# Inverse Hyena transform moved from plain fp32 matmuls to split float32r products, with new staging, semaphores and SBUF placement

A Trainium2 kernel in raw Bass, reviewed for correctness before it was run.

## The reference

~~~python
import math
import jax, jax.numpy as jnp
from jax import lax
import numpy as np
D_MODEL = 2048
BATCH = 1
SEQ = 256
DEPTH = 1
D_MIX = D_MODEL
CONF_WIDTH = D_MIX // 2
HYENA_WIDTH = D_MIX - CONF_WIDTH
CONF_KERNEL = 31
SHORT_KERNEL = 3
HYENA_ORDER = 2
HYENA_EMB = 33
HYENA_FILTER_ORDER = 64
HYENA_INNER_MLPS = 2
HYENA_FAST_DECAY = 0.3
HYENA_SLOW_DECAY = 1.5
HYENA_TARGET = 1e-2
N_MEM = 256
XATTN_HEADS = 4
XATTN_HEAD_DIM = D_MODEL // XATTN_HEADS
D_FF = 5632
FFN_KERNEL = 3
EPS = 1e-6
IN_COLS = 2 * CONF_WIDTH + (HYENA_ORDER + 1) * HYENA_WIDTH
kernel_name = "hybrid_conformer_hyena_encoder_block"
F32 = jnp.float32
def rms_norm(x, g):
    xf = x.astype(F32)
    y = xf * lax.rsqrt(jnp.mean(xf * xf, axis=-1, keepdims=True) + EPS)
    return (y * g.astype(F32)).astype(x.dtype)
def layer_norm(x, g, b):
    xf = x.astype(F32)
    xc = xf - jnp.mean(xf, axis=-1, keepdims=True)
    y = xc * lax.rsqrt(jnp.mean(xc * xc, axis=-1, keepdims=True) + EPS)
    return (y * g.astype(F32) + b.astype(F32)).astype(x.dtype)
def depthwise_conv_centred(u, w, b):
    pad = w.shape[0] // 2
    y = lax.conv_general_dilated(
        u, w[:, None, :].astype(u.dtype), window_strides=(1,), padding=[(pad, pad)],
        dimension_numbers=("NWC", "WIO", "NWC"), feature_group_count=u.shape[-1])
    return y + b.astype(u.dtype)
def conformer_conv_group(p, dw_w, dw_b, ln_g, ln_b):
    a, gate = jnp.split(p, 2, axis=-1)
    u = a * jax.nn.sigmoid(gate)
    u = depthwise_conv_centred(u, dw_w, dw_b)
    u = layer_norm(u, ln_g, ln_b)
    return jax.nn.silu(u)
def hyena_position_features(length):
    t = jnp.linspace(0.0, 1.0, length, dtype=F32)[:, None]
    w = 2.0 * math.pi * jnp.arange(length, dtype=F32)[:, None] / length
    bands = (HYENA_EMB - 1) // 2
    f = jnp.linspace(1e-4, bands - 1, bands, dtype=F32)[None, :]
    z = jnp.concatenate([t, jnp.cos(f * w), -jnp.sin(f * w)], axis=-1)
    return t, z
def hyena_filters(length, w1, b1, w_inner, b_inner, w_filt, sin_freq):
    t, z = hyena_position_features(length)
    freq = sin_freq.astype(F32)
    h = jnp.sin(freq * (z @ w1.astype(F32) + b1.astype(F32)))
    for i in range(HYENA_INNER_MLPS):
        h = jnp.sin(freq * (h @ w_inner[i].astype(F32) + b_inner[i].astype(F32)))
    h = (h @ w_filt.astype(F32)).reshape(length, HYENA_ORDER, 2, HYENA_WIDTH)
    max_decay = math.log(HYENA_TARGET) / HYENA_FAST_DECAY
    min_decay = math.log(HYENA_TARGET) / HYENA_SLOW_DECAY
    deltas = jnp.abs(jnp.linspace(min_decay, max_decay, HYENA_WIDTH, dtype=F32))
    h = h * jnp.exp(-t[:, :, None, None] * deltas)
    k_fwd = h[:, :, 0]
    k_bwd = h[:, :, 1]
    k2 = jnp.concatenate(
        [k_fwd, jnp.zeros((1, HYENA_ORDER, HYENA_WIDTH), F32), k_bwd[: length - 1][::-1]], axis=0)
    return k2 * lax.rsqrt(jnp.sum(k2 * k2, axis=0, keepdims=True) + EPS)
def fft_conv_two_sided(u, k2, skip):
    length = u.shape[1]
    uf = jnp.fft.rfft(u.astype(F32), n=2 * length, axis=1)
    kf = jnp.fft.rfft(k2, n=2 * length, axis=0)
    y = jnp.fft.irfft(uf * kf[None], n=2 * length, axis=1)[:, :length]
    return (y + u.astype(F32) * skip.astype(F32)).astype(u.dtype)
def hyena_group(p, short_w, short_b, k2, skip):
    uc = depthwise_conv_centred(p, short_w, short_b)
    chunks = jnp.split(uc, HYENA_ORDER + 1, axis=-1)
    z = chunks[0]
    for o in range(HYENA_ORDER):
        z = chunks[o + 1] * fft_conv_two_sided(z, k2[:, o], skip[o])
    return z
def cross_attention(h, m, w_q, w_k, w_v, w_o):
    b, s, _ = h.shape
    n_mem = m.shape[1]
    q = (h @ w_q).reshape(b, s, XATTN_HEADS, XATTN_HEAD_DIM)
    k = (m @ w_k).reshape(b, n_mem, XATTN_HEADS, XATTN_HEAD_DIM)
    v = (m @ w_v).reshape(b, n_mem, XATTN_HEADS, XATTN_HEAD_DIM)
    scores = jnp.einsum("bshd,bmhd->bhsm", q, k).astype(F32) * (XATTN_HEAD_DIM ** -0.5)
    probs = jax.nn.softmax(scores, axis=-1).astype(v.dtype)
    o = jnp.einsum("bhsm,bmhd->bshd", probs, v).reshape(b, s, D_MODEL)
    return o @ w_o
def conv_glu_ffn(h, w_up, dw_w, dw_b, w_down):
    gate, val = jnp.split(h @ w_up, 2, axis=-1)
    gate = depthwise_conv_centred(gate, dw_w, dw_b)
    return (jax.nn.silu(gate) * val) @ w_down
def setup_inputs(seed: int = 0) -> dict:
    key = jax.random.key(seed)
    ks = iter(jax.random.split(key, 40))
    def nrm(shape, scale):
        return jax.random.normal(next(ks), shape, F32) * scale
    def gain(shape):
        return 1.0 + nrm(shape, 0.02)
    L = DEPTH
    return {
        "x": nrm((BATCH, SEQ, D_MODEL), 1.0),
        "mem": nrm((BATCH, N_MEM, D_MODEL), 1.0),
        "g_mix": gain((L, D_MODEL)),
        "w_in": nrm((L, D_MODEL, IN_COLS), D_MODEL ** -0.5),
        "conf_dw_w": nrm((L, CONF_KERNEL, CONF_WIDTH), CONF_KERNEL ** -0.5),
        "conf_dw_b": nrm((L, CONF_WIDTH), 0.02),
        "conf_ln_g": gain((L, CONF_WIDTH)),
        "conf_ln_b": nrm((L, CONF_WIDTH), 0.02),
        "hyena_short_w": nrm((L, SHORT_KERNEL, (HYENA_ORDER + 1) * HYENA_WIDTH), SHORT_KERNEL ** -0.5),
        "hyena_short_b": nrm((L, (HYENA_ORDER + 1) * HYENA_WIDTH), 0.02),
        "hyena_w1": nrm((L, HYENA_EMB, HYENA_FILTER_ORDER), HYENA_EMB ** -0.5),
        "hyena_b1": nrm((L, HYENA_FILTER_ORDER), 0.02),
        "hyena_w_inner": nrm((L, HYENA_INNER_MLPS, HYENA_FILTER_ORDER, HYENA_FILTER_ORDER), HYENA_FILTER_ORDER ** -0.5),
        "hyena_b_inner": nrm((L, HYENA_INNER_MLPS, HYENA_FILTER_ORDER), 0.02),
        "hyena_w_filt": nrm((L, HYENA_FILTER_ORDER, HYENA_ORDER * 2 * HYENA_WIDTH), HYENA_FILTER_ORDER ** -0.5),
        "hyena_sin_freq": gain((L, HYENA_FILTER_ORDER)),
        "hyena_skip": nrm((L, HYENA_ORDER, HYENA_WIDTH), 0.1),
        "w_out": nrm((L, D_MIX, D_MODEL), D_MIX ** -0.5),
        "g_xattn": gain((L, D_MODEL)),
        "g_mem": gain((L, D_MODEL)),
        "w_q": nrm((L, D_MODEL, D_MODEL), D_MODEL ** -0.5),
        "w_k": nrm((L, D_MODEL, D_MODEL), D_MODEL ** -0.5),
        "w_v": nrm((L, D_MODEL, D_MODEL), D_MODEL ** -0.5),
        "w_o": nrm((L, D_MODEL, D_MODEL), D_MODEL ** -0.5),
        "g_ffn": gain((L, D_MODEL)),
        "w_ffn_up": nrm((L, D_MODEL, 2 * D_FF), D_MODEL ** -0.5),
        "ffn_dw_w": nrm((L, FFN_KERNEL, D_FF), FFN_KERNEL ** -0.5),
        "ffn_dw_b": nrm((L, D_FF), 0.02),
        "w_ffn_down": nrm((L, D_FF, D_MODEL), D_FF ** -0.5),
        "g_final": gain((D_MODEL,)),
    }
def reference(x, mem, g_mix, w_in, conf_dw_w, conf_dw_b, conf_ln_g, conf_ln_b,
              hyena_short_w, hyena_short_b, hyena_w1, hyena_b1, hyena_w_inner, hyena_b_inner,
              hyena_w_filt, hyena_sin_freq, hyena_skip, w_out, g_xattn, g_mem,
              w_q, w_k, w_v, w_o, g_ffn, w_ffn_up, ffn_dw_w, ffn_dw_b, w_ffn_down, g_final):
    length = x.shape[1]
    for l in range(DEPTH):
        p = rms_norm(x, g_mix[l]) @ w_in[l]
        p_conf = p[..., : 2 * CONF_WIDTH]
        p_hyena = p[..., 2 * CONF_WIDTH:]
        y_conf = conformer_conv_group(p_conf, conf_dw_w[l], conf_dw_b[l], conf_ln_g[l], conf_ln_b[l])
        k2 = hyena_filters(length, hyena_w1[l], hyena_b1[l], hyena_w_inner[l], hyena_b_inner[l],
                           hyena_w_filt[l], hyena_sin_freq[l])
        y_hyena = hyena_group(p_hyena, hyena_short_w[l], hyena_short_b[l], k2, hyena_skip[l])
        x = x + jnp.concatenate([y_conf, y_hyena], axis=-1) @ w_out[l]
        x = x + cross_attention(rms_norm(x, g_xattn[l]), rms_norm(mem, g_mem[l]),
                                w_q[l], w_k[l], w_v[l], w_o[l])
        x = x + conv_glu_ffn(rms_norm(x, g_ffn[l]), w_ffn_up[l], ffn_dw_w[l], ffn_dw_b[l], w_ffn_down[l])
    return rms_norm(x, g_final)
_drawn_inputs = setup_inputs
def setup_inputs(seed=0):
    import zlib
    import numpy as np
    out = dict(_drawn_inputs(seed))
    spreads = {}
    factors = {'g_mix': 2.69,
     'conf_dw_b': 3.758,
     'conf_ln_g': 6.101,
     'conf_ln_b': 7.475,
     'g_xattn': 8.0,
     'g_mem': 8.0,
     'g_ffn': 12.79,
     'ffn_dw_b': 18.062,
     'g_final': 8.136}
    for name, (base, spread) in spreads.items():
        noise = np.random.default_rng([zlib.crc32(name.encode()), seed]).standard_normal(out[name].shape)
        drawn = base * np.exp(spread * noise) if base else spread * noise
        out[name] = __import__('jax').numpy.asarray(drawn.astype(out[name].dtype))
    for name, factor in factors.items():
        out[name] = (out[name] * factor).astype(out[name].dtype)
    return out
~~~

## The kernel before

This version passed the check below.

Parts that the change does not touch are left out, as marked.

~~~python
from contextlib import ExitStack
import concourse.bass as bass
import numpy as np
from concourse import mybir
F32 = mybir.dt.float32
F32R = mybir.dt.float32r
ALU = mybir.AluOpType
ACT = mybir.ActivationFunctionType
AX_X = mybir.AxisListType.X
P = 128
S = 256
D = 2048
KT = D // P
HALF = 512
CONF = 1024
HY = 1024
TAPS = 31
HEADS = 4
FF = 5632
SLABS = FF // 512
RING = 4
MLP = 64
FEATURES = 33
EPS = 1e-6
SM_SCALE = float(D // HEADS) ** -0.5
PANELS = 30
SLOTS = 2 * PANELS
CONF_PANELS = [("gate", 0), ("value", 0), ("gate", 1), ("value", 1)]
HYENA_PANELS = [(0, 0), (1, 0), (0, 1), (1, 1), (2, 0), (2, 1)]
K0, V0, OUT0, Q0, O0 = 10, 14, 18, 22, 26
COL = {}
# ... lines 32 to 38 left out
PARAM_COLS = _at
SIDE = [("mlp0", "R"), ("mlp1", "R"), ("mlp2", "R"), ("stats0", "L"),
# ... lines 41 to 51 left out
SHORT = ((11, 0), (12, 1), (14, 0), (16, 0), (18, 0), (20, 0))
SPEC_IM = ((4, 1), (7, 1), (10, 1), (13, 2))
TURNS = ((12, 1), (13, 1), (15, 1), (17, 1))
SCORES = ((46, 2), (48, 2), (50, 2), (52, 1))
SOFTMAX = ((46, 3), (48, 3), (50, 3), (52, 2))
TURN_PROBS = ((47, 1), (49, 1), (51, 1), (52, 3))
ATTEND = ((47, 3), (49, 3), (51, 3), (53, 0))
FIRST_TAPS = ([(s, j) for s in (15, 17, 19) for j in (0, 2)]
# ... lines 60 to 71 left out
SIDE_AT, SIDE_FREE_END = side_counts()
# ... lines 73 to 78 left out
def block_program(nc, x_t, mem_t, params, w_in, w1, w_inner, w_filt, skip, w_out, w_q, w_k, w_v,
                  w_o, w_up, w_down, filter_dft, dft, idft, decay, features, out):
    KB = 1024
# ... lines 82 to 84 left out
    with ExitStack() as ctx:
        def sem(name):
            return ctx.enter_context(nc.semaphore(name))
# ... lines 88 to 102 left out
        folded = at("folded", 94, [P, 4, HALF])
        mem_x = at("mem_x", 86, [P, KT, S])
        keys_hi = at("keys_hi", 86, [P, KT, S], F32R)
        keys_lo = at("keys_lo", 102, [P, KT, S], F32R)
        values_hi = [at(f"values_hi{h}", 118 + 8 * h, [P, 2, HALF], F32R) for h in range(HEADS)]
        values_lo = [at(f"values_lo{h}", 122 + 8 * h, [P, 2, HALF], F32R) for h in range(HEADS)]
        spec = [at("spec_first", 102, [P, 2, 5, HALF]), at("spec_second", 122, [P, 2, 5, HALF])]
        filter_dft_raw = at("filter_dft_raw", 112, [P, 2, 640])
        filter_dft_hi = at("filter_dft_hi", 142, [P, 2, 640], F32R)
        filter_dft_lo = at("filter_dft_lo", 147, [P, 2, 640], F32R)
        folded_lo = at("folded_lo", 94, [P, 4, HALF], F32R)
        folded_hi = [at(f"folded_hi{f}", 132, [P, 4, HALF], F32R) for f in range(3)]
        folded_hi.append(at("folded_hi3", 184, [P, 4, HALF], F32R))
        k_squares = [at(f"k_squares{f}", 132 if f < 3 else 184, [P, 4, HALF]) for f in range(4)]
        dft_sb = at("dft_sb", 142, [P, 2, 512])
        idft_sb = at("idft_sb", 146, [P, 4, S])
        u = at("u", 152, [P, 8, S])
        conf = at("conf", 160, [P, 8, S])
        v_t = at("v_t", 168, [P, 2, 2, HALF])
        x1_t = at("x1_t", 176, [P, 2, 2, HALF])
        x2 = at("x2", 184, [P, 8, S])
        decay_sb = at("decay_sb", 184, [P, 4, HALF])
        spectrum = at("spectrum", 192, [P, 4, HALF])
        sigm = at("sigm", 192, [P, 4, S])
        skip_sb = at("skip_sb", 196, [P, HALF])
        k_norm = at("k_norm", 198, [P, HALF])
        w_filt_sb = at("w_filt_sb", 200, [P, 2, HALF])
        w_filt_hi = at("w_filt_hi", 176, [P, 2, HALF], F32R)
        w_filt_lo = at("w_filt_lo", 180, [MLP, 2, HALF], F32R)
        cross = at("cross", 200, [P, 2, HALF])
        turned = at("turned", 200, [P, 4, S])
        proj = at("proj", 192, [P, 4, S])
        squares_x = at("squares_x", 168, [P, 4, 4, S])
        sum_x = at("sum_x", 206.5, [P, S])
        tapped = at("tapped", 206.5, [P, S])
        squares_m = at("squares_m", 196, [P, 1, 4, S])
        sum_m = at("sum_m", 204, [P, S])
        inv_mem = at("inv_mem", 205, [P, S])
        feat = at("feat", 102, [FEATURES, S])
# ... lines 142 to 167 left out
        stream = ctx.enter_context(nc.psum_tensor("stream", [P, 4, 2, S], F32))
        side = ctx.enter_context(nc.psum_tensor("side", [P, 4, 512], F32))
# ... lines 170 to 182 left out
        x_again_landed = sem("x_again_landed")
        out_written = sem("out_written")
        zeroed, ident_made, made = sem("zeroed"), sem("ident_made"), sem("made")
        angle_step, sin_done = sem("angle_step"), sem("sin_done")
        squared, fold_step, folded_in = sem("squared"), sem("fold_step"), sem("folded_in")
        rms_ready, mem_scaled = sem("rms_ready"), sem("mem_scaled")
        a_hi_done, a_ready = sem("a_hi_done"), sem("a_ready")
        k_squared, k_summed, k_norm_ready = sem("k_squared"), sem("k_summed"), sem("k_norm_ready")
        k_folded, spec_done = sem("k_folded"), sem("spec_done")
        hidden_hi_done, hidden_lo_done = sem("hidden_hi_done"), sem("hidden_lo_done")
        w_filt_hi_done, w_filt_split = sem("w_filt_hi_done"), sem("w_filt_split")
        filter_dft_hi_done, filter_dft_split = sem("filter_dft_hi_done"), sem("filter_dft_split")
        folded_hi_done, folded_split = sem("folded_hi_done"), sem("folded_split")
        short_center, short_left, short_done = sem("short_center"), sem("short_left"), sem("short_done")
        product_step, product_done = sem("product_step"), sem("product_done")
        sigmoid_done, glu_gate_ready = sem("sigmoid_done"), sem("glu_gate_ready")
        mean_summed, squares_summed = sem("mean_summed"), sem("squares_summed")
        conf_center = sem("conf_center")
        conf_taps, tap_product, conf_taps_pool = sem("conf_taps"), sem("tap_product"), sem("conf_taps_pool")
        conf_squared, ln_step, conf_done = sem("conf_squared"), sem("ln_step"), sem("conf_done")
        memory_hi_done, q_hi_done, q_split, prob_t_hi_done = (
            sem("memory_hi_done"), sem("q_hi_done"), sem("q_split"), sem("prob_t_hi_done"))
        peak_done, shift_done = sem("peak_done"), sem("shift_done")
        inv_total_done, prob_ready, o_hi_done = sem("inv_total_done"), sem("prob_ready"), sem("o_hi_done")
        ffn_par_ready, gate_center, gate_left = sem("ffn_par_ready"), sem("gate_center"), sem("gate_left")
        gate_done, silu_done, silu_scaled = sem("gate_done"), sem("silu_done"), sem("silu_scaled")
        h_hi_done, h_ready = sem("h_hi_done"), sem("h_ready")
        down_full, down_added = sem("down_full"), sem("down_added")
        final_squares_used, y_gained, last_gained, y_done, y_done_pool = (
            sem("final_squares_used"), sem("y_gained"), sem("last_gained"), sem("y_done"), sem("y_done_pool"))
        block = ctx.enter_context(nc.Block())
# ... lines 214 to 223 left out
        A_PHASE = [0, 1, 3, 4]
        A_NEXT = [0, K0, OUT0, Q0, O0]
# ... lines 226 to 233 left out
        def _(sp):
# ... lines 235 to 246 left out
            def load_piece(p, source):
                slot = p % RING
                sp.dma_start(raw[:, slot, :].rearrange("p (k n) -> p k n", k=2),
                             source).then_inc(raw_landed[slot], 16)
            sp.dma_start(feat[:, :], features).then_inc(mlp_landed, 16)
            sp.dma_start(w1_sb[:, :], w1).then_inc(mlp_landed, 16)
            sp.dma_start(par[:, :], params).then_inc(params_landed, 16)
            for s in range(SLOTS):
                f = (s - 1) // 3
                if s and (s - 1) % 3 == 0 and f < 4:
                    if f:
                        sp.wait_ge(w_filt_split, f)
                    half, order = f // 2, f % 2
                    w = w_filt.rearrange("k (o d c) -> k o d c", o=2, d=2)
# ... lines 261 to 263 left out
                if s in (2, 7):
                    if s == 7:
                        sp.wait_ge(side_free["R"], emptied("taps1", "R"))
                    sp.dma_start(decay_sb[:, :, :], decay[s // 7]).then_inc(decay_landed, 16)
                if s and (s - 1) % 3 == 2 and f < 4:
                    if f:
                        sp.wait_ge(spec_done, f)
                    half, order = f // 2, f % 2
                    sp.dma_start(skip_sb[:, :], skip[order:order + 1, half * HALF:(half + 1) * HALF]
                                 .to_broadcast([P, HALF])).then_inc(skip_landed, 16)
                if s == 3:
                    sp.dma_start(filter_dft_raw[:, :, :], filter_dft).then_inc(filter_dft_landed, 16)
                if s == 15:
                    sp.wait_ge(side_full["L"], filled("spec_im3", "L"))
                    sp.dma_start(dft_sb[:, :, :], dft).then_inc(dft_landed, 16)
                    sp.dma_start(idft_sb[:, :, :], idft).then_inc(dft_landed, 16)
                if s == 38:
                    sp.wait_ge(a_ready, 12)
                    sp.dma_start(x[:, :, :], x_t).then_inc(x_again_landed, 16)
                for p in range(4 * s, 4 * s + 4):
                    if s == 0:
                        sp.dma_start(x_first[:, 4 * p:4 * p + 4, :], x_t[:, 4 * p:4 * p + 4, :]).then_inc(x_landed[p], 16)
                    if p >= RING:
                        sp.wait_ge(lo_done, p - RING + 1)
                    if s == 15:
                        g = p % 4
                        sp.dma_start(mem_x[:, 4 * g:4 * g + 4, :], mem_t[:, 4 * g:4 * g + 4, :]).then_inc(mem_landed[g], 16)
                    w, c0 = panel_source(p // 8)
                    load_piece(p, rows(w, (p % 8) * 256, c0))
                    if p == 0:
                        sp.dma_start(w_inner_sb[:, 0:2, :], w_inner.rearrange("l k n -> k l n")).then_inc(w_inner_landed, 16)
                        sp.dma_start(w_inner_sb[:, 2, :], w_inner[1]).then_inc(w_inner_landed, 16)
            with sp.Fori(0, SLABS) as i:
                for j in range(16):
                    sp.wait_ge(lo_done, i * 16 + (FFN_PIECE0 + j - RING + 1))
                    load_piece(j, rows(w_up, (j % 8) * 256, i * HALF + (j // 8) * FF))
            with sp.Fori(0, SLABS) as g:
                for j in range(8):
                    sp.wait_ge(lo_done, g * 8 + (DOWN_PIECE0 + j - RING + 1))
                    load_piece(j, rows(w_down, g * 512 + (j % 2) * 256, (j // 2) * HALF))
            for g in (1, 2, 3, 0):
                if g == 0:
                    sp.wait_ge(y_done_pool, 1)
                else:
                    sp.wait_ge(y_done, g)
                sp.dma_start(out[:, 4 * g:4 * g + 4, :], y_out[:, 4 * g:4 * g + 4, :]).then_inc(out_written, 16)
            sp.wait_ge(out_written, 64)
        @block.gpsimd
        def _(pool):
# ... lines 313 to 327 left out
            def fold_squares(n, g):
# ... lines 329 to 336 left out
                else:
                    add(sq[:, 0, :], sq[:, 0, :], sq[:, 1, :])
                    pool.wait_ge(folded_in, 4 * n + g)
                    add(total_sq[:, :], total_sq[:, :], sq[:, 0, :], folded_in)
            def sum_filter(f):
# ... lines 342 to 399 left out
        def _(pe):
            def products(out_, wh, wl, ah, al, start, stop, shared):
                pe.matmul(out_, wh, ah, start=start, stop=False, skip_group_check=shared)
                pe.matmul(out_, wh, al, start=False, stop=False, skip_group_check=shared)
# ... lines 404 to 422 left out
            def piece(banks, slot, j, swapped, act_hi, act_lo, kt, first, last):
                if swapped:
                    for m in range(2):
# ... lines 426 to 432 left out
                        if last and m == 0:
                            mm.then_inc(stream_full[banks], 1)
                    mm.then_inc(piece_used, 1)
                    return
                for t in range(4):
# ... lines 438 to 443 left out
                    if last and t == 1:
                        mm.then_inc(stream_full[banks], 1)
                mm.then_inc(piece_used, 1)
            def claim(name, pairs):
                for b in pairs:
                    if before(name, b):
                        pe.wait_ge(side_free[b], before(name, b))
            def statistics(n):
                b = norm_phase(n)[5]
                claim(f"stats{n}", b)
                pe.wait_ge(folded_in, 4 * n + 4)
                pe.matmul(pair(b)[:, 0, 0:S], ones[:, :], norm_phase(n)[4][:, :],
                          start=True, stop=True).then_inc(side_full[b], 1)
# ... lines 457 to 468 left out
            def filter_taps(f):
# ... lines 470 to 473 left out
                for d in range(2):
                    for t in range(2):
                        h = bass.ds(1 - d + t * P, P)
                        pe.matmul(side[:, 2 * d + t, :], hidden_hl[:, h], w_filt_hi[:, d, :], start=True, stop=False)
                        mm = pe.matmul(side[:, 2 * d + t, :], hidden_hl[0:MLP, h], w_filt_lo[:, d, :], start=False, stop=True)
                    mm.then_inc(side_full["LR"[d]], 1)
            def filter_energy(f):
                claim(f"energy{f}", "L")
# ... lines 482 to 497 left out
                spectrum_tile(f, 2, 2, 0)
                spectrum_tile(f, 3, 3, 1).then_inc(side_full["R"], 1)
            def filter_spectrum_im(f):
                claim(f"spec_im{f}", "L")
                spectrum_tile(f, 0, 4, 1).then_inc(side_full["L"], 1)
            def turn(e):
                claim(f"turn{e}", "L")
                pe.wait_ge(short_done, 2 * (e + 1))
                for t in range(2):
                    for c in range(4):
                        mm = pe.transpose(side[:, t, bass.ts(c, P)], turned[:, c, bass.ts(t, P)], ident[:, :])
                mm.then_inc(side_full["L"], 1)
            def transform(c):
                claim(f"dft{c}", "LR")
                if c == 0:
                    pe.wait_ge(dft_landed, 32)
                order, half = c // 2, c % 2
                if order == 0:
                    pe.wait_ge(side_free["L"], emptied(f"turn{2 * half}", "L"))
                else:
                    pe.wait_ge(side_free["L"], emptied(f"idft{half}", "L"))
                source = (v_t, x1_t)[order]
                for j in range(4):
                    for k in range(2):
                        mm = pe.matmul(side[:, j, :], dft_sb[:, k, bass.ts(j, P)], source[:, half, k, :],
                                       start=(k == 0), stop=(k == 1))
                    if j % 2:
                        mm.then_inc(side_full["LR"[j // 2]], 1)
            def transform_back(c):
                claim(f"idft{c}", "L")
                pe.wait_ge(product_done, 2 * (c + 1))
                if c < 2:
                    for t in range(2):
                        for k in range(4):
                            mm = pe.matmul(side[:, t, :], idft_sb[:, k, bass.ts(t, P)], spectrum[:, k, :],
                                           start=(k == 0), stop=(k == 3))
                else:
                    for t in range(4):
                        for k in range(4):
                            mm = pe.matmul(side[:, t // 2, bass.ts(t % 2, S)], spectrum[:, k, bass.ts(t, P)],
                                           idft_sb[:, k, :], start=(k == 0), stop=(k == 3))
                mm.then_inc(side_full["L"], 1)
            def channel_sum(name, summed):
                claim(name, "R")
                pe.wait_ge(summed, 1)
                pe.matmul(side[:, 2, 0:S], ones[:, :], u[:, 0, :], start=True, stop=True).then_inc(side_full["R"], 1)
            def scores(h):
                claim(f"scores{h}", "R")
                pe.wait_ge(q_split, h + 1)
                for t in range(2):
                    for k in range(4):
                        q_ = bass.ts(t, P)
                        mm = products(side[:, 2, bass.ts(t, S)], q_hi[:, k, q_], q_lo[:, k, q_],
                                      keys_hi[:, 4 * h + k, :], keys_lo[:, 4 * h + k, :], k == 0, k == 3, False)
                mm.then_inc(side_full["R"], 1)
            def turn_probs(h):
                claim(f"turn_p{h}", "L")
                pe.wait_ge(prob_ready, h + 1)
                for m in range(2):
                    for t in range(2):
                        mm = pe.transpose(side[:, 0, bass.ds(m * S + t * P, P)], prob[:, t, bass.ts(m, P)], ident[:, :])
                mm.then_inc(side_full["L"], 1)
            def attend(h):
                claim(f"pv{h}", "L")
                for t in range(4):
                    for m in range(2):
                        v = bass.ts(t, P)
                        mm = products(side[:, t // 2, bass.ts(t % 2, S)], values_hi[h][:, m, v], values_lo[h][:, m, v],
                                      prob_t_hi[:, m, :], prob_t_lo[:, m, :], m == 0, m == 1, False)
                mm.then_inc(side_full["L"], 1)
            def side_product(s, j):
                if (s, j) == (0, 0):
# ... lines 570 to 626 left out
            def down_group(g, first, last):
                for j in range(8):
# ... lines 629 to 637 left out
                    for t in range(4):
# ... lines 639 to 646 left out
                        if last and half == 1 and t == 1:
                            mm.then_inc(down_full, 1)
                    mm.then_inc(piece_used, 1)
            pe.wait_ge(h_ready, SLABS - 1)
            down_group(0, True, False)
# ... lines 652 to 674 left out
        def _(act):
# ... lines 676 to 703 left out
            def mix_hi(g):
                act.wait_ge(piece_used, group_free(2, g))
                source = conf[:, 4 * g:4 * g + 4, :] if g < 2 else x2[:, 4 * g - 8:4 * g - 4, :]
                act.activation(a_hi[:, 4 * g:4 * g + 4, :], source, ACT.Copy).then_inc(a_hi_done, 4)
            def column(name, i):
                return par[:, COL[name] + i:COL[name] + i + 1]
# ... lines 710 to 720 left out
            def evacuate_turned(e):
                part, half = HYENA_PANELS[e]
                act.wait_ge(side_full["L"], filled(f"turn{e}", "L"))
                act.activation((v_t, x1_t)[part][:, half, :, :], pair("L"), ACT.Copy).then_inc(side_free["L"], 1)
            def filter_square(f):
                act.wait_ge(side_free["R"], emptied(f"taps{f}", "R"))
# ... lines 727 to 748 left out
            def evacuate_probs(h):
                act.wait_ge(side_full["L"], filled(f"turn_p{h}", "L"))
                act.activation(prob_t_hi[:, :, :], side[:, 0, :].rearrange("p (a b) -> p a b", a=2),
                               ACT.Copy).then_inc(prob_t_hi_done, 1)
            def split_head(h):
                act.wait_ge(side_full["L"], filled(f"pv{h}", "L"))
                act.activation(b_hi[:, 4 * h:4 * h + 4, :], pair("L").rearrange("p a (t s) -> p (a t) s", t=2),
                               ACT.Copy).then_inc(o_hi_done, 1)
            def sine(layer):
                act.wait_ge(angle_step, 5 * (layer + 1))
                n = P if layer == 2 else MLP
                act.activation(hidden[0:n, layer % 2, 1:S + 1], angle[0:n, :], ACT.Sin).then_inc(sin_done, 1)
                if layer == 2:
                    act.wait_ge(sin_done, 3)
                    act.activation(hidden_hl[:, :], hidden[:, 0, 0:S + 1], ACT.Copy).then_inc(hidden_hi_done, 1)
            def filter_weights_hi(f):
                act.wait_ge(w_filt_landed, 32 * (f + 1))
                if f == 0:
                    act.wait_ge(folded_in, 4)
                else:
                    act.wait_ge(side_full["R"], filled(f"taps{f - 1}", "R"))
                act.activation(w_filt_hi[:, :, :], w_filt_sb[:, :, :], ACT.Copy).then_inc(w_filt_hi_done, 1)
            def filter_folded_hi(f):
                act.wait_ge(side_full["L"], filled(f"energy{f}", "L"))
                act.wait_ge(k_folded, 2 * f + 2)
                act.activation(folded_hi[f][:, :, :], folded[:, :, :], ACT.Copy).then_inc(folded_hi_done, 1)
            act.wait_ge(made, 3)
            act.activation(warm[:, 0:1], eps[:, :], ACT.Sin)
# ... lines 777 to 785 left out
            for s in range(SLOTS):
                for j in range(4):
# ... lines 788 to 793 left out
                        i = s // 4
                        for b in range(2):
                            act.wait_ge(stream_free[b], i + 1)
                        act.activation(sigm[:, :, :], sigm[:, :, :], ACT.Sigmoid).then_inc(sigmoid_done, 1)
                    if (s, j) == (2, 2):
                        act.wait_ge(filter_dft_landed, 16)
                        act.activation(filter_dft_hi[:, :, :], filter_dft_raw[:, :, :], ACT.Copy).then_inc(filter_dft_hi_done, 1)
                    if j == 1 and s in (1, 4, 7, 10):
                        filter_weights_hi(s // 3)
                    if j == 3 and s in (2, 5, 8, 11):
                        filter_root(s // 3)
                    if j == 0 and s in (3, 6, 9, 12):
                        filter_folded_hi(s // 3 - 1)
                    if j == 1 and s in (4, 8):
                        conf_centers(s // 4 - 1)
                    if (s, j) in TURNS:
                        evacuate_turned(TURNS.index((s, j)))
                    if (s, j) in SHORT:
                        short_centers(SHORT.index((s, j)))
                    if s in (15, 16) and j == 1:
                        if s == 15:
                            act.wait_ge(spec_done, 4)
                        square(1, 2 * s - 30)
                    if s in (18, 19) and j in (1, 3):
                        g = 2 * (s - 18) + j // 2
                        act.wait_ge(mem_scaled, g + 1)
                        gain_hi(1, g)
                    if (s, j) == (34, 0):
                        for t in range(8):
                            if t % 4 == 0:
                                act.wait_ge(ln_step, 2 + t // 4)
# ... lines 825 to 866 left out
                if s in (45, 47, 49, 51):
                    h = (s - 45) // 2
                    for b in range(2):
                        act.wait_ge(stream_free[((Q0 + h) % 2) * 2 + b], (Q0 + h) // 2 + 1)
                    act.activation(q_hi[:, :, :], q[:, :, :], ACT.Copy).then_inc(q_hi_done, 1)
            def up_slab(i, first):
                for j in range(4, 20):
                    act.wait_ge(raw_landed[j % RING], i * 64 + 16 * ((FFN_PIECE0 + j) // RING + 1))
                    act.wait_ge(piece_used, i * 16 + (FFN_PIECE0 + j - RING + 1))
                    act.activation(w_hi[:, j % RING, :], raw[:, j % RING, :], ACT.Copy).then_inc(hi_done, 1)
                    if first and j == 10:
                        rms_root(3)
# ... lines 879 to 890 left out
                act.wait_ge(stream_free[3], i + (PANELS // 2 + 1))
                act.activation(h_hi[:, bass.ds(i * 4, 4), :], hv[:, :, :], ACT.Copy).then_inc(h_hi_done, 1)
            up_slab(0, True)
            with act.Fori(1, SLABS) as i:
                up_slab(i, False)
            def split_down(g, first, last):
                for j in range(first, last):
                    act.wait_ge(raw_landed[j % RING], g * 32 + 16 * ((DOWN_PIECE0 + j) // RING + 1))
                    act.wait_ge(piece_used, g * 8 + (DOWN_PIECE0 + j - RING + 1))
                    act.activation(w_hi[:, j % RING, :], raw[:, j % RING, :], ACT.Copy).then_inc(hi_done, 1)
            with act.Fori(0, SLABS - 1) as g:
                split_down(g, 4, 12)
# ... lines 903 to 923 left out
        def _(dve):
# ... lines 925 to 935 left out
            def split_piece(p):
                dve.wait_ge(hi_done, p + 1)
                dve.tensor_tensor(w_lo[:, p % RING, :], raw[:, p % RING, :],
                                  w_hi[:, p % RING, :].bitcast(F32), ALU.subtract).then_inc(lo_done, 1)
            def rms_inverse(n):
                b = norm_phase(n)[5]
# ... lines 942 to 952 left out
            def mix_lo(g):
                source = conf[:, 4 * g:4 * g + 4, :] if g < 2 else x2[:, 4 * g - 8:4 * g - 4, :]
                dve.wait_ge(a_hi_done, KT * 2 + 4 * g + 4)
                dve.tensor_tensor(a_lo[:, 4 * g:4 * g + 4, :], source,
                                  a_hi[:, 4 * g:4 * g + 4, :].bitcast(F32), ALU.subtract).then_inc(a_ready, 1)
            def normalise(panel, b, to):
                bank = (panel % 2) * 2 + b
# ... lines 960 to 1000 left out
            def filter_fold(f):
# ... lines 1002 to 1004 left out
                dve.tensor_tensor(folded[:, 0:2, :], taps[:, 0:2, :], taps[:, 2:4, :], ALU.add).then_inc(k_folded, 1)
                dve.tensor_tensor(folded[:, 2:4, :], taps[:, 0:2, :], taps[:, 2:4, :], ALU.subtract).then_inc(k_folded, 1)
            def filter_norm(f):
                dve.wait_ge(side_free["L"], emptied(f"energy{f}", "L"))
# ... lines 1009 to 1019 left out
                to = spec[f % 2]
                half = f // 2
                dve.wait_ge(side_full["L"], filled(f"spec_im{f}", "L"))
                dve.tensor_tensor(to[:, half, 4, :], side[:, 0, :], k_norm[:, :], ALU.mult).then_inc(side_free["L"], 1)
                dve.wait_ge(skip_landed, 16 * (f + 1))
                dve.wait_ge(side_free["L"], emptied(f"spec_im{f}", "L"))
                skip3 = skip_sb[:, :].rearrange("p (a n) -> p a n", a=1).to_broadcast([P, 3, HALF])
                dve.tensor_tensor(to[:, half, 0:3, :], to[:, half, 0:3, :], skip3, ALU.add).then_inc(spec_done, 1)
            def multiply(c, part):
                order, half = c // 2, c % 2
                k = spec[order]
                real, real_nyq = [k[:, half, 0, :], k[:, half, 1, :]], [k[:, half, 2, :], k[:, half, 1, :]]
                if part == 0:
                    if c == 0:
                        dve.wait_ge(short_done, 12)
                    dve.wait_ge(side_full["L"], filled(f"dft{c}", "L"))
                    dve.tensor_tensor(spectrum[:, 0:2, :], pair("L"), k[:, half, 0:2, :], ALU.mult)
                    dve.tensor_tensor(spectrum[:, 2:4, :], pair("L"), k[:, half, 3:5, :], ALU.mult).then_inc(side_free["L"], 1)
                if part == 1:
                    dve.wait_ge(side_full["R"], filled(f"dft{c}", "R"))
                    if c:
                        dve.wait_ge(product_done, 2 * c)
                    dve.tensor_tensor(cross[:, :, :], pair("R"), k[:, half, 3:5, :], ALU.mult).then_inc(product_step, 1)
                    dve.wait_ge(product_step, 2 * c + 1)
                    dve.tensor_tensor(spectrum[:, 0:2, :], spectrum[:, 0:2, :], cross[:, :, :], ALU.subtract).then_inc(product_done, 1)
                if part == 2:
                    dve.wait_ge(product_done, 2 * c + 1)
                    dve.tensor_tensor(cross[:, 0, :], side[:, 2, :], real_nyq[0], ALU.mult).then_inc(product_step, 1)
                    dve.tensor_tensor(cross[:, 1, :], side[:, 3, :], real_nyq[1], ALU.mult).then_inc(side_free["R"], 1)
                    dve.wait_ge(side_free["R"], emptied(f"dft{c}", "R"))
                    dve.tensor_tensor(spectrum[:, 2:4, :], spectrum[:, 2:4, :], cross[:, :, :], ALU.add).then_inc(product_done, 1)
            def gate_by(c):
                dve.wait_ge(side_full["L"], filled(f"idft{c}", "L"))
                half = c % 2
                if c < 2:
# ... lines 1055 to 1074 left out
            def split_head(h):
                dve.wait_ge(o_hi_done, h + 1)
                dve.tensor_tensor(b_lo[:, 4 * h:4 * h + 4, :], pair("L").rearrange("p a (t s) -> p (a t) s", t=2),
                                  b_hi[:, 4 * h:4 * h + 4, :].bitcast(F32), ALU.subtract).then_inc(side_free["L"], 1)
            magic = 1.5 * 2.0 ** 23
            two_pi_hi = 6.28125
# ... lines 1081 to 1102 left out
            def memory_lo(panel):
                for b in range(2):
                    bank = (panel % 2) * 2 + b
                    dve.wait_ge(memory_hi_done, 2 * (panel - K0) + b + 1)
                    dve.tensor_tensor(memory_bank(panel, b, keys_lo, values_lo), stream_bank(bank),
                                      memory_bank(panel, b, keys_hi, values_hi).bitcast(F32),
                                      ALU.subtract).then_inc(stream_free[bank], 1)
            def filter_weights_lo(f):
                dve.wait_ge(w_filt_hi_done, f + 1)
                dve.tensor_tensor(w_filt_lo[:, :, :], w_filt_sb[0:MLP, :, :], w_filt_hi[0:MLP, :, :].bitcast(F32),
                                  ALU.subtract).then_inc(w_filt_split, 1)
            def filter_folded_lo(f):
                dve.wait_ge(folded_hi_done, f + 1)
                dve.tensor_tensor(folded_lo[:, :, :], folded[:, :, :], folded_hi[f][:, :, :].bitcast(F32),
                                  ALU.subtract).then_inc(folded_split, 1)
            mlp_angle(0)
            for p in range(4):
# ... lines 1120 to 1123 left out
            for s in range(SLOTS):
                for j in range(4):
# ... lines 1126 to 1130 left out
                    if (s, j) == (1, 1):
                        dve.wait_ge(hidden_hi_done, 1)
                        lo = hidden_hl[MLP:P, :]
                        dve.tensor_tensor(lo, hidden[MLP:P, 0, 0:S + 1], lo.bitcast(F32), ALU.subtract).then_inc(hidden_lo_done, 1)
                    if (s, j) == (2, 2):
                        dve.wait_ge(filter_dft_hi_done, 1)
                        dve.tensor_tensor(filter_dft_lo[:, :, :], filter_dft_raw[:, :, :],
                                          filter_dft_hi[:, :, :].bitcast(F32), ALU.subtract).then_inc(filter_dft_split, 1)
                    if j == 1 and s in (1, 4, 7, 10):
                        filter_weights_lo(s // 3)
                    if j == 0 and s in (2, 5, 8, 11):
                        filter_fold(s // 3)
                    if s in (3, 6, 9, 12):
                        if j == 1:
                            filter_folded_lo(s // 3 - 1)
                        if j == 2:
                            filter_norm(s // 3 - 1)
                    if (s, j) == (1, 2):
                        rms_inverse(0)
                    if (s, j) in SPEC_IM:
                        filter_finish_im(SPEC_IM.index((s, j)))
                    for side_ in range(2):
                        if (s, j - 1 - side_) in SHORT:
                            short_side(SHORT.index((s, j - 1 - side_)), side_)
                    if j == 1 and s in (22, 25, 28, 31):
                        gate_by((s - 22) // 3)
                    if j == 3 and s in (20, 23, 26, 29):
                        multiply((s - 20) // 3, 0)
                    if j < 2 and s in (21, 24, 27, 30):
                        multiply((s - 21) // 3, 1 + j)
                    if s in (18, 19) and j in (1, 3):
                        g = 2 * (s - 18) + j // 2
                        dve.wait_ge(mem_scaled, g + 1)
                        gain_lo(1, g)
                    if s in (34, 35) and j in (1, 3):
                        mix_lo(2 * (s - 34) + j // 2)
                    if (s, j) in ((42, 1), (42, 3), (43, 1)):
                        gain_lo(2, 2 * (s - 42) + j // 2)
                    if (s, j) in SCORES:
                        softmax_shift(SCORES.index((s, j)))
                    if (s, j) in SOFTMAX:
                        softmax_norm(SOFTMAX.index((s, j)))
                    if (s, j) in TURN_PROBS:
                        dve.wait_ge(prob_t_hi_done, TURN_PROBS.index((s, j)) + 1)
                        dve.tensor_tensor(prob_t_lo[:, :, :], side[:, 0, :].rearrange("p (a b) -> p a b", a=2),
                                          prob_t_hi[:, :, :].bitcast(F32), ALU.subtract).then_inc(side_free["L"], 1)
                    if (s, j) in ATTEND:
                        split_head(ATTEND.index((s, j)))
# ... lines 1179 to 1229 left out
                if s in (45, 47, 49, 51):
# ... lines 1231 to 1236 left out
                    dve.tensor_tensor(q_lo[:, :, :], q[:, :, :], q_hi[:, :, :].bitcast(F32),
                                      ALU.subtract).then_inc(q_split, 1)
            def up_slab(i, first):
                if not first:
                    dve.wait_ge(gate_done, i)
                dve.tensor_copy(ffn_par[:, :], par[:, bass.ds(i * 16 + COL["ffn"], 16)]).then_inc(ffn_par_ready, 1)
                for j in range(4, 20):
                    dve.wait_ge(hi_done, i * 16 + (FFN_PIECE0 + j + 1))
                    dve.tensor_tensor(w_lo[:, j % RING, :], raw[:, j % RING, :],
                                      w_hi[:, j % RING, :].bitcast(F32), ALU.subtract).then_inc(lo_done, 1)
                    if first and j == 10:
                        rms_inverse(3)
# ... lines 1249 to 1323 left out
PI_BELOW = float(np.nextafter(np.float32(np.pi), np.float32(0)))
# ... lines 1325 to 1355 left out
def kernel(x, mem, g_mix, w_in, conf_dw_w, conf_dw_b, conf_ln_g, conf_ln_b, hyena_short_w,
# ... lines 1357 to 1386 left out
    args = [nc.dram_tensor(n, a.shape, mybir.dt.from_np(a.dtype), kind="ExternalInput").ap()
            for n, a in arrays.items()]
    out = nc.dram_tensor("out", (P, KT, S), F32, kind="ExternalOutput").ap()
# ... lines 1390 to 1393 left out
~~~

## The change

The change runs `transform_back` as three float32r products on high and low parts, in place of plain fp32 matmuls. The inverse matrix arrives in `idft_raw` and is split once into `idft_hi` and `idft_lo`. Each of the four product spectra is rounded by ScalarE into `spectrum_hi[c]`, and VectorE leaves the residue in place as `spectrum_lo`. Space comes from regions whose owners are finished: the memory squares, `inv_mem`, half of `mem_x` and `v_t`.

~~~diff
--- before.py
+++ after.py
@@ -114,16 +114,20 @@
         folded_hi = [at(f"folded_hi{f}", 132, [P, 4, HALF], F32R) for f in range(3)]
         folded_hi.append(at("folded_hi3", 184, [P, 4, HALF], F32R))
         k_squares = [at(f"k_squares{f}", 132 if f < 3 else 184, [P, 4, HALF]) for f in range(4)]
         dft_sb = at("dft_sb", 142, [P, 2, 512])
-        idft_sb = at("idft_sb", 146, [P, 4, S])
+        idft_raw = at("idft_raw", 196, [P, 4, S])
+        idft_hi = at("idft_hi", 146, [P, 4, S], F32R)
+        idft_lo = [at("idft_lo_re", 150, [P, 2, S], F32R), at("idft_lo_im", 204, [P, 2, S], F32R)]
         u = at("u", 152, [P, 8, S])
         conf = at("conf", 160, [P, 8, S])
         v_t = at("v_t", 168, [P, 2, 2, HALF])
         x1_t = at("x1_t", 176, [P, 2, 2, HALF])
         x2 = at("x2", 184, [P, 8, S])
         decay_sb = at("decay_sb", 184, [P, 4, HALF])
         spectrum = at("spectrum", 192, [P, 4, HALF])
+        spectrum_lo = at("spectrum_lo", 192, [P, 4, HALF], F32R)
+        spectrum_hi = [at(f"spectrum_hi{c}", 168 if c else 94, [P, 4, HALF], F32R) for c in range(4)]
         sigm = at("sigm", 192, [P, 4, S])
         skip_sb = at("skip_sb", 196, [P, HALF])
         k_norm = at("k_norm", 198, [P, HALF])
         w_filt_sb = at("w_filt_sb", 200, [P, 2, HALF])
@@ -194,8 +198,10 @@
         filter_dft_hi_done, filter_dft_split = sem("filter_dft_hi_done"), sem("filter_dft_split")
         folded_hi_done, folded_split = sem("folded_hi_done"), sem("folded_split")
         short_center, short_left, short_done = sem("short_center"), sem("short_left"), sem("short_done")
         product_step, product_done = sem("product_step"), sem("product_done")
+        idft_landed, idft_hi_done, idft_split = sem("idft_landed"), sem("idft_hi_done"), sem("idft_split")
+        spectrum_hi_done, spectrum_split = sem("spectrum_hi_done"), sem("spectrum_split")
         sigmoid_done, glu_gate_ready = sem("sigmoid_done"), sem("glu_gate_ready")
         mean_summed, squares_summed = sem("mean_summed"), sem("squares_summed")
         conf_center = sem("conf_center")
         conf_taps, tap_product, conf_taps_pool = sem("conf_taps"), sem("tap_product"), sem("conf_taps_pool")
@@ -275,9 +281,11 @@
                     sp.dma_start(filter_dft_raw[:, :, :], filter_dft).then_inc(filter_dft_landed, 16)
                 if s == 15:
                     sp.wait_ge(side_full["L"], filled("spec_im3", "L"))
                     sp.dma_start(dft_sb[:, :, :], dft).then_inc(dft_landed, 16)
-                    sp.dma_start(idft_sb[:, :, :], idft).then_inc(dft_landed, 16)
+                if s == 19:
+                    sp.wait_ge(folded_in, 8)
+                    sp.dma_start(idft_raw[:, :, :], idft).then_inc(idft_landed, 16)
                 if s == 38:
                     sp.wait_ge(a_ready, 12)
                     sp.dma_start(x[:, :, :], x_t).then_inc(x_again_landed, 16)
                 for p in range(4 * s, 4 * s + 4):
@@ -509,9 +517,9 @@
                 mm.then_inc(side_full["L"], 1)
             def transform(c):
                 claim(f"dft{c}", "LR")
                 if c == 0:
-                    pe.wait_ge(dft_landed, 32)
+                    pe.wait_ge(dft_landed, 16)
                 order, half = c // 2, c % 2
                 if order == 0:
                     pe.wait_ge(side_free["L"], emptied(f"turn{2 * half}", "L"))
                 else:
@@ -524,19 +532,24 @@
                     if j % 2:
                         mm.then_inc(side_full["LR"[j // 2]], 1)
             def transform_back(c):
                 claim(f"idft{c}", "L")
-                pe.wait_ge(product_done, 2 * (c + 1))
+                if c == 0:
+                    pe.wait_ge(idft_split, 2)
+                pe.wait_ge(spectrum_split, c + 1)
+                hi = spectrum_hi[c]
                 if c < 2:
                     for t in range(2):
                         for k in range(4):
-                            mm = pe.matmul(side[:, t, :], idft_sb[:, k, bass.ts(t, P)], spectrum[:, k, :],
-                                           start=(k == 0), stop=(k == 3))
+                            i = bass.ts(t, P)
+                            mm = products(side[:, t, :], idft_hi[:, k, i], idft_lo[k // 2][:, k % 2, i],
+                                          hi[:, k, :], spectrum_lo[:, k, :], k == 0, k == 3, False)
                 else:
                     for t in range(4):
                         for k in range(4):
-                            mm = pe.matmul(side[:, t // 2, bass.ts(t % 2, S)], spectrum[:, k, bass.ts(t, P)],
-                                           idft_sb[:, k, :], start=(k == 0), stop=(k == 3))
+                            i = bass.ts(t, P)
+                            mm = products(side[:, t // 2, bass.ts(t % 2, S)], hi[:, k, i], spectrum_lo[:, k, i],
+                                          idft_hi[:, k, :], idft_lo[k // 2][:, k % 2, :], k == 0, k == 3, False)
                 mm.then_inc(side_full["L"], 1)
             def channel_sum(name, summed):
                 claim(name, "R")
                 pe.wait_ge(summed, 1)
@@ -805,8 +818,15 @@
                     if j == 0 and s in (3, 6, 9, 12):
                         filter_folded_hi(s // 3 - 1)
                     if j == 1 and s in (4, 8):
                         conf_centers(s // 4 - 1)
+                    if (s, j) == (19, 3):
+                        act.wait_ge(idft_landed, 16)
+                        act.activation(idft_hi[:, :, :], idft_raw[:, :, :], ACT.Copy).then_inc(idft_hi_done, 1)
+                    if j == 2 and s in (21, 24, 27, 30):
+                        c = (s - 21) // 3
+                        act.wait_ge(product_done, 2 * c + 2)
+                        act.activation(spectrum_hi[c][:, :, :], spectrum[:, :, :], ACT.Copy).then_inc(spectrum_hi_done, 1)
                     if (s, j) in TURNS:
                         evacuate_turned(TURNS.index((s, j)))
                     if (s, j) in SHORT:
                         short_centers(SHORT.index((s, j)))
@@ -1031,8 +1051,9 @@
                 real, real_nyq = [k[:, half, 0, :], k[:, half, 1, :]], [k[:, half, 2, :], k[:, half, 1, :]]
                 if part == 0:
                     if c == 0:
                         dve.wait_ge(short_done, 12)
+                        dve.wait_ge(idft_split, 2)
                     dve.wait_ge(side_full["L"], filled(f"dft{c}", "L"))
                     dve.tensor_tensor(spectrum[:, 0:2, :], pair("L"), k[:, half, 0:2, :], ALU.mult)
                     dve.tensor_tensor(spectrum[:, 2:4, :], pair("L"), k[:, half, 3:5, :], ALU.mult).then_inc(side_free["L"], 1)
                 if part == 1:
@@ -1153,8 +1174,18 @@
                         if (s, j - 1 - side_) in SHORT:
                             short_side(SHORT.index((s, j - 1 - side_)), side_)
                     if j == 1 and s in (22, 25, 28, 31):
                         gate_by((s - 22) // 3)
+                    if (s, j) == (20, 0):
+                        dve.wait_ge(idft_hi_done, 1)
+                        for k in range(2):
+                            dve.tensor_tensor(idft_lo[k][:, :, :], idft_raw[:, 2 * k:2 * k + 2, :],
+                                              idft_hi[:, 2 * k:2 * k + 2, :].bitcast(F32), ALU.subtract).then_inc(idft_split, 1)
+                    if j == 3 and s in (21, 24, 27, 30):
+                        c = (s - 21) // 3
+                        dve.wait_ge(spectrum_hi_done, c + 1)
+                        dve.tensor_tensor(spectrum_lo[:, :, :], spectrum[:, :, :], spectrum_hi[c][:, :, :].bitcast(F32),
+                                          ALU.subtract).then_inc(spectrum_split, 1)
                     if j == 3 and s in (20, 23, 26, 29):
                         multiply((s - 20) // 3, 0)
                     if j < 2 and s in (21, 24, 27, 30):
                         multiply((s - 21) // 3, 1 + j)
~~~

## The check

The check is the build for the chip, then a run in the instruction-level simulator with its race detector on. The run must end, and the outputs must be finite and agree with the reference within bounds. The ways it can end:

A. it passes
B. a data race: two accesses to the same memory (SBUF, PSUM or DRAM) that nothing orders, a PSUM bank conflict among them
C. a semaphore race: a wait that different increments can meet, or an increment or clear that is not ordered with a wait and can change what the wait sees
D. deadlock or hang: instructions wait on each other for ever, whether the build finds the cycle, the simulator stops, or the run times out
E. NaN or inf turns up in an output or on the way
F. wrong values: finite, but they differ from the reference by more than the check allows
G. a read of memory that was never written or still holds another tile's data, or an access out of bounds
H. the build refuses the kernel: no space, an operand or instruction that the hardware rules do not allow, or a check of the builder such as low-precision accumulation
I. the chip stops the program with an error

## The review, before the run

Addresses below are KiB per partition. Pieces are numbered 4·s + j.

**`idft_raw` (196–200).** It covers `skip_sb`, `k_norm`, `squares_m` and the top of `spectrum`.
- The filter users end at `spec_done` 4, which ScalarE awaits before squaring memory.
- Pool's reads of `squares_m` end at the eighth `folded_in`, and SP waits `folded_in, 8` before the DMA.
- `proj` and `sigm` stop at 196, so short convolutions still in flight are not touched.
- The first `spectrum` write, `multiply(0, 0)`, waits `idft_split, 2`. Those increments follow `idft_hi_done`, so both readers of `idft_raw` are finished.

**Does the SP wait stall?** At s = 19, SP has already queued pieces through 75. `folded_in` 8 is already needed for `mem_scaled` at (18,1), which needs nothing from slot 19. There is no cycle.

**`idft_hi` (146–150) and `idft_lo_re` (150–152).** They replace `filter_dft_hi/lo`, last read by `spec_im3`. SP waited for that fill at s = 15, before the DMA that ScalarE awaits. VectorE waited for it in `filter_finish_im`. `u` starts at 152.

**`idft_lo_im` (204–206).** It covers `sum_m` and `inv_mem`. VectorE waits `mem_scaled` 4 at (19,3), before writing at (20,0). This assumes the scaling is the last use of `inv_mem`, which fits `memory_lo` taking the stream bank unscaled.

**`spectrum_hi[0]` (94–102).** This is the second half of `mem_x`.
- `gain_hi` and `gain_lo` finish in slot 19. ScalarE writes after `product_done` 2, which VectorE signals after its last gain.
- Keys panels 10 and 11 write 86–94. Panel 12, the first into 94–98, fills at the end of slot 25, behind `transform_back(0)` in PE order.

**`spectrum_hi[1..3]` (168–176).** This is `v_t`, last read by `transform(1)`. `product_done` 4 requires `dft1` to be full. The skip is folded into the filter spectrum, so `v_t` has no later use. Rewriting for c = 2 and 3 waits on products that need the next forward transform, behind the previous inverse on PE.

**`spectrum_lo` over `spectrum`.** ScalarE reads first and VectorE waits `spectrum_hi_done, c + 1`. That also covers VectorE's own write-then-read, since ScalarE waited `2 * c + 2`. Input and output patterns coincide, as with `folded_lo`. The next `multiply` waits for `dft{c+1}` on L, after the PE reads.

**Counts.** `dft_landed` receives one DMA, and its wait drops to 16. `idft_landed` gets 16, `idft_hi_done` 1, `idft_split` 2, and `spectrum_hi_done` and `spectrum_split` 4 each. Every wait matches, and each semaphore has one producer.

**Cycles.** ScalarE at (21,2) needs VectorE at (21,1), whose piece 85 needs only `hi_done` 86. VectorE at (21,3) splits piece 87 first. ScalarE can produce it once `piece_used` is 84, meaning PE has finished slot 20. An inverse at (21,0) or later cannot deadlock, and `gate_by` at (22,1) points to about (22,0). The pattern repeats every three slots.

**Matmuls.** Operand order follows `products(out, wh, wl, ah, al)` in both branches. `idft_lo[k // 2][:, k % 2]` matches the `2 * k:2 * k + 2` split. Outputs are 512 or 256 columns, within one bank as the Trainium skill's "PSUM — Partial Sum Buffer" page requires. For c ≥ 2, two groups share a bank one after the other. That page says a starting matmul clears bits, not data, so the finished half survives. `scores` and `attend` do the same. Every float32r operand is written through a float32r view.

**Numerics.** Only the low×low term is dropped, as elsewhere in the kernel.

**Least trusted place.** The reuse of 204–206 and 150–152 through about slot 31 deserves the least trust, because some buffer declarations are omitted. A layer-norm temporary there would race if written before the last inverse. `ln_step` consumers at (34,0) and VectorE's wait in `gate_by(3)` at (31,1) make that unlikely.

Chances: A 88%, B 5%, C 1%, D 2%, E 0.5%, F 1.5%, G 0.5%, H 1%, I 0.5%.

Forecast: A

## The result

The version passed the check.

## Why

No earlier try of this change is shown, and no run with a part left out. The evidence is two passes, before and after. What follows is read from the code, and every "would have" is not run.

**Landing zone of the inverse matrix.** `idft_raw` lies at 196–200 KiB, over `squares_m`, `skip_sb`, `k_norm` and the upper half of `spectrum`.
- SP waits `sp.wait_ge(folded_in, 8)` before the DMA, so Pool's reads of the memory squares are over.
- ScalarE writes those squares only after `act.wait_ge(spec_done, 4)`, so the filter users of the region are over too.
- On the printed lines, the piece ring would not replace this wait. At s = 19 SP has last waited for `lo_done` 72 (piece 75), which VectorE signals no later than slot 17. Its first printed `mem_scaled` wait comes at (18, 1). Without the `folded_in` line, nothing printed orders the DMA after Pool's reads.

**From raw matrix to first product.** `multiply(0, 0)` overwrites the raw matrix through `spectrum[:, 2:4, :]`. The new `dve.wait_ge(idft_split, 2)` puts that after both subtractions. These follow `idft_hi_done`, so ScalarE's read is over as well.

**Residue written over its source.** `spectrum_lo` shares all its bytes with `spectrum`. VectorE waits `spectrum_hi_done, c + 1`, so ScalarE has read the full value first. PE waits `spectrum_split, c + 1`. Had PE waited on `spectrum_hi_done` instead, it could have read the full spectrum as the low part, a race with VectorE. The next product waits for `filled(f"dft{c}", "L")` with its own c. That transform follows the inverse on PE, assuming the slot order that the VectorE schedule implies.

**Borrowed space.**
- `spectrum_hi[0]` takes 94–102, the second half of `mem_x`. ScalarE writes it after `product_done` 2, which VectorE signals after its `gain_lo` steps in slots 18 and 19. Keys panels 10 and 11 land in 86–94, so panel 12 is the first to reach 94, at the end of slot 25.
- `spectrum_hi[1]` to `[3]` take `v_t`. Product c = 1 needs both halves of `dft1`, the last transform that reads `v_t`.
- `idft_lo_im` takes 204–206 after `mem_scaled` 4, awaited at (19, 3).

**Counts.** The second DMA left `dft_landed`, and its wait fell from 32 to 16. A wait left at 32 would have held PE for ever at the first forward transform. `idft_split` gets 2, `spectrum_hi_done` and `spectrum_split` 4 each, as awaited.

**Numbers.** Both branches of `transform_back` pass high and low parts in the order of `products`. `idft_lo[k // 2][:, k % 2, ...]` matches the write from `2 * k:2 * k + 2`. List entries swapped on one side only, in the read or in the write, would have paired each high part with another row block's residue.

**Not settled.** Several helpers and buffer declarations are omitted, so later owners of 150–152 and 204–206 are closed by the pass, not by a printed line. The pass gives no error margin and no time, so it shows neither a gain nor a loss from the split products.

## On a chip

A simulator pass leaves open how precisely the chip rounds and multiplies float32r operands, on which the three-product split rests; nothing shown states this. It also gives no timing for the added ScalarE and VectorE work, and nothing shown measures it.

## The review in hindsight

The forecast was right. The deciding step was taking each borrowed region by its KiB range and naming the last old reader and the line that orders it. Examples are `folded_in, 8` for `idft_raw` and `idft_split, 2` before the first product. The paragraph of counts closed another possible slip, the `dft_landed` wait that had to fall with the moved DMA.

Two steps are thinner than they read. The argument against a cycle rests on the inverse running at about (22, 0), which is inferred from `gate_by` at (22, 1) because the PE schedule is omitted. It also gives step (s, j) of ScalarE and VectorE the piece 4·s + j, while `up_slab`, whose `range(4, 20)` starts four pieces into the slab, suggests that the splits run one slot ahead; the claim that an inverse at (21, 0) cannot deadlock is therefore not established. The closing point on 150–152 and 204–206 cites `ln_step` consumers at (34, 0). A wait there tells when results are used, not when some omitted temporary is first written, so it supports the conclusion only weakly. The review did mark this place as the least trusted.

It also argued that the new SP wait closes no cycle, but did not show that the ring alone fails to order the new DMA. On the printed lines, that is what makes the `folded_in` line necessary.

## What to carry to other kernels

When a change borrows memory from finished owners, write down each byte range and, for every old reader or writer and next writer, the wait that separates them; being far apart in the schedule is not an order. When a transfer moves to another semaphore, recount every wait on the old one, since a DMA increments by 16 and a wait kept at the old total may never end. When a residue is written over its source, check that the consumer waits for the split and the next producer waits for the consumer.
